# A change to a kernel

A Trainium2 kernel in raw Bass for eight cores. Each change is traced through the code before it is run; then its result is given, and at the end why.

## The inputs

From the reference program:

~~~python
D_MODEL = 2048
BATCH = 8
SEQ = 2048
DEPTH = 1
HEAD_DIM = 128
N_HEADS_A = 8
N_HEADS_B = 8
D_A = N_HEADS_A * HEAD_DIM
D_B = N_HEADS_B * HEAD_DIM
D_MIX = D_A + D_B
IDX_HEADS = 16
IDX_DIM = 64
DSA_TOPK_MAX = 256
MOBA_BLOCK = 256
MOBA_TOPK_MAX = 3
DSA_Q_CHUNK = 64
MOBA_Q_CHUNK = 16
RMS_EPS = 1e-6
NEG_INF = -1e30
COL_WIDTHS = [D_A, D_A, D_A, D_A,
              IDX_HEADS * IDX_DIM, IDX_DIM, IDX_HEADS,
              D_B, D_B, D_B, D_B]
D_IN = sum(COL_WIDTHS)
COL_SPLITS = [int(s) for s in np.cumsum(COL_WIDTHS)[:-1]]
def setup_inputs(seed: int = 0) -> dict:
    key = jax.random.key(seed)
    ks = jax.random.split(key, 12)
    nrm = jax.random.normal
    x = nrm(ks[0], (BATCH, SEQ, D_MODEL), jnp.float32)
    c = nrm(ks[1], (BATCH, D_MODEL), jnp.float32)
    w_ada = nrm(ks[2], (DEPTH, D_MODEL, 3 * D_MODEL), jnp.float32) * (0.5 * D_MODEL ** -0.5)
    b_ada = 0.01 * nrm(ks[3], (DEPTH, 3 * D_MODEL), jnp.float32)
    g_norm = 1.0 + 0.02 * nrm(ks[4], (DEPTH, D_MODEL), jnp.float32)
    w_in = nrm(ks[5], (DEPTH, D_MODEL, D_IN), jnp.float32) * D_MODEL ** -0.5
    q_norm_a = 1.0 + 0.02 * nrm(ks[6], (DEPTH, HEAD_DIM), jnp.float32)
    k_norm_a = 1.0 + 0.02 * nrm(ks[7], (DEPTH, HEAD_DIM), jnp.float32)
    k_norm_idx = 1.0 + 0.02 * nrm(ks[8], (DEPTH, IDX_DIM), jnp.float32)
    q_norm_b = 1.0 + 0.02 * nrm(ks[9], (DEPTH, HEAD_DIM), jnp.float32)
    k_norm_b = 1.0 + 0.02 * nrm(ks[10], (DEPTH, HEAD_DIM), jnp.float32)
    w_out = nrm(ks[11], (DEPTH, D_MIX, D_MODEL), jnp.float32) * D_MIX ** -0.5
    return {"x": x, "c": c, "w_ada": w_ada, "b_ada": b_ada, "g_norm": g_norm, "w_in": w_in,
            "q_norm_a": q_norm_a, "k_norm_a": k_norm_a, "k_norm_idx": k_norm_idx,
            "q_norm_b": q_norm_b, "k_norm_b": k_norm_b, "w_out": w_out}
~~~

## The kernel

This version passes the check below. Parts that the changes do not touch are left out, as marked.

~~~python
import numpy as np
import ml_dtypes
import concourse.bass as bass
import concourse.mybir as mybir
from contextlib import ExitStack
from concourse.bass_utils import run_bass_kernel_spmd
F32 = mybir.dt.float32
BF16 = mybir.dt.bfloat16
U8 = mybir.dt.uint8
AF = mybir.ActivationFunctionType
ALU = mybir.AluOpType
AX = mybir.AxisListType
L = 2048
D = 2048
NB = 16
DIN = 9296
NIT = 14
TOPK = 256
MASKV = -60000.0
EPS = 1e-6
NEG = -1.0e30
QB = ((0, 1024, 2048, 3072), (5200, 6224, 7248, 8272))
UNITS = (8, 9, 10, 11, 12, 13, 14, 15, 0, 1, 2, 3, 4, 5, 6, 7)
GROUPS = ("q0", "q1", "q2", "q3", "k0", "k1", "k2", "k3", "z0", "z1", "v0", "v1", "z2", "z3", "v2", "v3")
LAST_K = (3, 11, 23, 39)
SPAN = (128, 128, 256, 512, 512, 512, 512, 512)
class Sem:
    def __init__(self, name, step=1):
        self.name = name
        self.step = step
        self.handle = None
        self.count = 0
        self.value = {}
    def up(self, *event):
        self.count += self.step
        self.value[event] = self.count
        return self.handle, self.step
    def at(self, *event):
        return self.handle, self.value.get(event, 1)
class Dry:
    def _op(self, *args, **kwargs):
        return self
    then_inc = wait_ge = matmul = transpose = activation = dma_start = memset = max = _op
    tensor_copy = tensor_tensor = tensor_scalar = scalar_tensor_tensor = tensor_reduce = reciprocal = affine_select = _op
def chunks(n, w=512):
    return [(c0, min(w, n - c0)) for c0 in range(0, n, w)]
def mtoff(i):
    return 2048 * i - 64 * i * (i - 1)
def tiles():
    return [(j, i, (max(4 * j, i) - 4 * j) * 128) for j in range(4) for i in range(4 * j + 4)]
TILES = tiles()
def merged(*parts):
    total = [max(sum(c for c, _ in part), 1e-9) for part in parts]
    done = [0.0] * len(parts)
    at = [0] * len(parts)
    while any(at[i] < len(parts[i]) for i in range(len(parts))):
        i = min((i for i in range(len(parts)) if at[i] < len(parts[i])), key=lambda i: (done[i] + parts[i][at[i]][0] / 2) / total[i])
        cost, step = parts[i][at[i]]
        done[i] += cost
        at[i] += 1
        if step is not None:
            yield cost, step
# ... lines 63 to 77 left out
def index_scores(p):
    for tb in (p, 15 - p):
        for ch, (c0, cw) in enumerate(chunks(128 * (tb + 1))):
            cost = 0.06 + cw / 2400.0
            yield cost, ("L", tb, ch, 0)
            yield cost, ("L", tb, ch, 1)
            for h in range(16):
                if h < 14:
                    yield cost, ("L", tb, ch, h + 2)
                yield cost, ("A", tb, ch, h)
        if p < 7:
            yield 0.0, ("DG", p + 1 if tb == p else 14 - p)
def attention(p):
    ahead = 1 if p < 9 else 2
    yield 3.0, None
    for k in range(ahead):
        yield 0.25, ("S", k)
    yield 3.0, None
    for k, (j, i, c0) in enumerate(TILES):
        w = (512 - c0) / 512.0
        if k + ahead < 40:
            yield 0.22 * w + 0.1, ("S", k + ahead)
        yield 0.44 * w, ("PV", k)
        if k == LAST_K[j]:
            yield 1.0, None
            yield 0.0, ("D", j)
            yield 1.5, None
            yield 0.0, ("Y", j)
            if j < 3:
                yield 3.0, None
def bisection(p):
    yield 3.0, None
    yield 3.0, ("R",)
    for k in range(NIT):
        yield 3.6, ("B", k)
    for tb in (p - 1, 16 - p):
        yield 2.0, ("K", tb)
    yield 2.0, None
    for tb in (p - 1, 16 - p):
        for g in range((tb + 8) // 8):
            yield 2.5, ("MT", tb, g)
def gate_columns(p):
    for kh in range(16):
        yield 3.0, ("GA", p - 9, kh)
    yield 3.0, ("GM", p - 9)
def steps(p):
    fill = []
    if p < 16:
        fill = list(projections(p))
    if p < 8:
        fill = list(merged(fill, list(index_scores(p))))
    parts = [fill]
    if p >= 1:
        parts.append(list(attention(p)))
    if 1 <= p <= 8:
        parts.append(list(bisection(p)))
    if 9 <= p <= 12:
        parts.append(list(gate_columns(p)))
    return [step for _, step in merged(*[part for part in parts if part])] + ([("BM", 0), ("BM", 1)] if p < 8 else [])
ORDER = [steps(p) for p in range(17)]
RING = {}
for _p in range(17):
    for _s in ORDER[_p]:
        if _s[0] in ("S", "L", "N", "GT", "BM", "MT", "GM"):
            RING[(_p,) + _s] = len(RING)
LOGIT = {}
CHUNK = {}
for _p in range(8):
    for _s in ORDER[_p]:
        if _s[0] == "L":
            LOGIT[_s[1:]] = len(LOGIT)
        if _s[0] == "A" and _s[3] == 0:
            CHUNK[_s[1:3]] = len(CHUNK)
CHUNKS = list(CHUNK)
BANK = {}
PREV = {}
_user = {}
for _p in range(16):
    for _m in range(16):
        _b = 4 + _m % 2 if _p < 8 else (4, 5, 3)[(16 * (_p - 8) + _m) % 3]
        BANK[_p, _m] = _b
        PREV[_p, _m] = _user.get(_b)
        _user[_b] = (_p, _m)
def build_nc():
    nc = bass.Bass("TRN2", target_bir_lowering=False)
    def dram(n, s, dt=F32, kind="ExternalInput"):
        return nc.dram_tensor(n, s, dt, kind=kind).ap()
# ... lines 165 to 187 left out
    def sb(n, s, dt):
        return es.enter_context(nc.sbuf_tensor(n, s, dt))
    with es:
        hT_t = sb("hT", [128, 16 * 2048], BF16)
        RP_t = [sb("RP%d" % i, [128, 8192], BF16) for i in range(2)]
        W_t = sb("W", [128, 8192], BF16)
        stg_t = [sb("stg%d" % i, [128, 8 * 128], F32) for i in range(2)]
        mask_t = sb("mask", [128, 8704], BF16)
        bmT_t = sb("bmT", [128, 2048], BF16)
        RI = sb("RI", [128, 20480], BF16)
        M = sb("M", [128, 5760], BF16)
        P_t = sb("P", [128, 2048], BF16)
        sqt_t = sb("sqt", [128, 1024], BF16)
        sd = sb("sd", [128, 512], F32)[:, :]
        sd2 = sb("sd2", [128, 512], F32)[:, :]
        cbf = sb("cbf_s", [128, 512], BF16)
        pow2 = sb("pow2_s", [128, 32], F32)
        onesf = sb("onesf", [128, 128], F32)
        ksb = sb("ksb", [128, 8], BF16)[:, :]
        small = sb("small", [128, 432], F32)
        PS = [es.enter_context(nc.psum_tensor("ps%d" % i, [128, 512], F32))[:, :] for i in range(8)]
        acc, o_ps, den_ps = PS[3], PS[6], PS[7]
        hT = hT_t[:, :].rearrange("p (a t) -> p a t", a=16)
        qT, kT, szT = ([t[:, 2048 * r:2048 * (r + 1)] for t in RP_t] for r in range(3))
        vflat = [t[:, 6144:8192] for t in RP_t]
        Vv = [v.rearrange("p (a d) -> p a d", a=16) for v in vflat]
        W = [W_t[:, 2048 * r:2048 * (r + 1)].rearrange("p (a n) -> p a n", a=16) for r in range(4)]
        wwi = W[1][:, :, 0:16]
        stg = [t[:, :].rearrange("p (a n) -> p a n", a=8) for t in stg_t]
        accs = [RI[:, 4352 * i:4352 * (i + 1)].bitcast(F32) for i in range(2)]
        kiT = RI[:, 8704:10752]
        kiT_hi = RI[:, 10752:12800]
        qi = [RI[:, 12800 + 1024 * i:12800 + 1024 * (i + 1)].rearrange("p (a t) -> p a t", a=8) for i in range(2)]
        dgs = [RI[:, 14848 + 2048 * i:14848 + 2048 * (i + 1)].rearrange("p (h n) -> p h n", h=16) for i in range(2)]
        wtok = RI[:, 18944:19456].bitcast(F32).rearrange("p (a h) -> p a h", a=16)
        gtf = RI[:, 19456:19712].bitcast(F32)
        gt = gtf.rearrange("p (a n) -> p a n", a=16)
        m8 = RI[:, 19712:19968].bitcast(F32).rearrange("p (a n) -> p a n", a=16)
        past = RI[:, 19968:20224].bitcast(F32).rearrange("p (a n) -> p a n", a=16)
        mbt = RI[:, 20224:20352]
# ... lines 228 to 247 left out
        Pt = [P_t[:, i * 512:(i + 1) * 512] for i in range(4)]
# ... lines 249 to 251 left out
        ones_bf = cbf[:, 128:256]
# ... lines 253 to 278 left out
        t_ring = Sem("t_ring")
        t_acc = Sem("t_acc")
        t_pv = Sem("t_pv")
# ... lines 282 to 286 left out
        a_ring = Sem("a_ring")
        a_rs = Sem("a_rs")
        a_score = Sem("a_score")
        a_den = Sem("a_den")
        v_mod = Sem("v_mod")
        v_ada = Sem("v_ada")
        v_x = Sem("v_x")
        v_norm = Sem("v_norm")
        v_proj = Sem("v_proj")
        v_dg = Sem("v_dg")
        v_top = Sem("v_top")
        v_mask = Sem("v_mask")
        v_gate = Sem("v_gate")
        v_pm = Sem("v_pm")
        v_y = Sem("v_y")
        v_out = Sem("v_out")
        p_const = Sem("p_const")
        p_cast = Sem("p_cast")
        p_top = Sem("p_top")
        p_wo = Sem("p_wo")
        sems = [d_const, d_c, *d_ada, *d_x, *d_w, *d_qs, *d_qi, *d_ys, d_yr, *d_gada, d_gb, *d_xo, *d_out,
                t_mod, t_x, t_proj, t_ring, t_acc, t_pv, t_out, a_mod, a_x, a_proj, a_sq, a_ring, a_rs, a_score, a_den,
                v_mod, v_ada, v_x, v_norm, v_proj, v_dg, v_top, v_mask, v_gate, v_pm, v_y, v_out, p_const, p_cast, p_top, p_wo]
        def slab(n):
            if n < 8:
                return 4096 + 128 * n, 128, [(W[n % 4], 0, 128)], (("qi", n - 4, 3) if n >= 4 else None)
            if n == 8:
                return 5120, 80, [(W[0][:, :, 0:64], 0, 64), (W[0][:, :, 64:128], 0, 64), (wwi, 64, 80)], ("qi", 5, 3)
            p, i = divmod(n - 9, 4)
            r = (0, 1, 3, 2)[i]
            last = (p - 1, (3, 7, 13, 15)[i]) if p else (("ki", 3), ("wi", 15), ("qi", 7, 3), ("qi", 6, 3))[i]
            u = UNITS[p]
            return QB[u // 8][r] + 128 * (u % 8), 128, [(W[r], 0, 128)], last
        def block_of(tb):
            slot = 0 if tb < 8 else 1
            pair = tb if tb < 8 else 15 - tb
            c0 = 0 if tb < 8 else 128 * (pair + 1)
            return accs[pair % 2][:, c0:c0 + 128 * (tb + 1)], slot, c0
        def released(p, m):
            if PREV[p, m] is None:
                if BANK[p, m] == 3:
                    return a_score.at(*CHUNKS[-1])
                return v_norm.at("ki", 2 + m)
            pp, pm = PREV[p, m]
            g, i = GROUPS[pm][0], int(GROUPS[pm][1])
            if g == "z":
                return a_proj.at("z", pp, i)
            if g == "v":
                return v_proj.at("v", pp, i)
            return v_norm.at(pp, i + (4 if g == "k" else 0))
        def sp(e):
            def load(n):
                c0, ncol, casts, last = slab(n)
                for hf in range(2):
                    if n:
                        e.wait_ge(*p_cast.at(n - 1, hf))
                    e.dma_start(out=stg[hf][:, :, 0:ncol], in_=win_v[:, 8 * hf:8 * hf + 8, c0:c0 + ncol]).then_inc(*d_w[hf].up(n))
            def load_x(tb):
                e.dma_start(out=xs[tb % 8], in_=x_d[tb * 128:(tb + 1) * 128, :]).then_inc(*d_x[tb % 8].up(tb))
            def load_qi(tb):
                slot = 0 if tb < 8 else 1
                e.dma_start(out=qi[slot], in_=qi_v[:, :, tb * 128:(tb + 1) * 128]).then_inc(*d_qi[slot].up(tb))
            e.dma_start(out=c2, in_=c2_d).then_inc(*d_c.up())
            for n in range(32):
                q, r = divmod(n, 8)
                if n >= 8:
                    e.wait_ge(*v_ada.at(n - 8, 1))
                e.dma_start(out=adaw[n % 8], in_=wada_v[:, 2 * r:2 * r + 2, 1024 * q:1024 * (q + 1)]).then_inc(*d_ada[n % 8].up(n))
                if n == 4:
                    for dst, src in ((identf, identf_d), (cbf[:, :], cbf_d), (pow2[:, :], pow2_d), (biasc, biasc_d), (bsh, bsh_d),
                                     (bsc, bsc_d), (g2, g2_d), (gains, gains_d)):
                        e.dma_start(out=dst, in_=src).then_inc(*d_const.up("all"))
                if n in (12, 14, 16, 18):
                    load_x((n - 12) // 2)
# ... lines 361 to 379 left out
            def load_gate(n):
                q, kh = divmod(n, 16)
                if n >= 2:
                    e.wait_ge(*v_ada.at("gate", *divmod(n - 2, 16)))
                e.dma_start(out=gadaw[n % 2], in_=wada_d[kh * 128:(kh + 1) * 128, 4096 + 512 * q:4608 + 512 * q]).then_inc(*d_gada[n % 2].up(n))
# ... lines 385 to 419 left out
            def load_wo(cc):
                for hf in range(2):
                    e.wait_ge(*(p_wo.at(cc - 1, hf) if cc else p_cast.at(72, hf)))
                    e.dma_start(out=stg[hf], in_=wout_v[:, 8 * hf:8 * hf + 8, cc * 128:(cc + 1) * 128]).then_inc(*d_w[hf].up("wo", cc))
            for cc in range(4):
                load_wo(cc)
            for nt in range(64):
                dc, tb = divmod(nt, 16)
                sl = nt % 4
                if nt >= 4:
                    e.wait_ge(*v_out.at(nt - 4))
                else:
                    e.wait_ge(*d_ys[sl].at(7))
# ... lines 433 to 437 left out
        def pool(e):
            e.memset(onesf[:, :], 1.0).then_inc(*p_const.up("ones"))
            e.memset(epsc, EPS).then_inc(*p_const.up("eps"))
            def cast(n):
                c0, ncol, casts, last = slab(n)
                if last is not None:
                    e.wait_ge(*t_proj.at(*last))
                for hf in range(2):
                    e.wait_ge(*d_w[hf].at(n))
                    for dst, s0, s1 in casts:
                        e.tensor_copy(out=dst[:, 8 * hf:8 * hf + 8, :], in_=stg[hf][:, :, s0:s1]).then_inc(*p_cast.up(n, hf))
            for n in range(4):
                cast(n)
            e.wait_ge(*a_x.at("ss", 15))
            e.memset(bmT, 0.0).then_inc(*p_const.up("bmT"))
            e.wait_ge(*t_x.at(3, 15))
            e.wait_ge(*p_const.at("bmT"))
            e.memset(kiT_hi[0:64, :], 0.0).then_inc(*p_const.up("ki_hi"))
            e.wait_ge(*p_const.at("ki_hi"))
            e.memset(kiT[64:128, :], 0.0).then_inc(*p_const.up("ki"))
            e.wait_ge(*p_const.at("ki"))
            e.memset(past, NEG).then_inc(*p_const.up("neg"))
            e.wait_ge(*p_const.at("neg"))
            for n in range(1, 8):
                e.memset(past[:, 2 * n:2 * n + 2, 0:n], 0.0).then_inc(*p_const.up("past"))
            for n in range(4, 13):
                cast(n)
            for p in range(17):
                for s in ORDER[p]:
                    if s[0] == "W":
                        if p < 15:
                            cast(13 + 4 * p + s[1])
                    elif s[0] == "R":
                        for tb in (p - 1, 16 - p):
                            a, slot, c0 = block_of(tb)
                            e.wait_ge(*a_score.at(tb, tb // 4))
                            if tb >= 2:
                                e.wait_ge(*v_top.at("range", tb))
                            e.affine_select(out=a[:, tb * 128:(tb + 1) * 128], in_=a[:, tb * 128:(tb + 1) * 128], pattern=[[-1, 128]],
                                            compare_op=ALU.is_ge, fill=NEG, base=0, channel_multiplier=1).then_inc(*p_top.up(tb))
            e.wait_ge(*t_proj.at(15, 15))
            e.wait_ge(*a_ring.at(RING[12, "GM", 3]))
            for cc in range(16):
                for hf in range(2):
                    e.wait_ge(*d_w[hf].at("wo", cc))
                    e.tensor_tensor(out=wob[:, 8 * hf:8 * hf + 8, cc * 128:(cc + 1) * 128], in0=stg[hf],
                                    in1=gatebc[:, cc * 128:(cc + 1) * 128].unsqueeze(1).to_broadcast([128, 8, 128]),
                                    op=ALU.mult).then_inc(*p_wo.up(cc, hf))
        def act(e):
            e.wait_ge(*d_c.at())
            e.activation(out=sc, in_=c2, func=AF.Silu).then_inc(*a_mod.up("silu"))
            def sum_sq(tb):
                e.wait_ge(*d_x[tb % 8].at(tb))
                if tb:
                    e.wait_ge(*a_x.at("std", tb - 1))
                e.activation(out=xjunk, in_=xs[tb % 8], func=AF.Square, accum_out=ss[:, tb:tb + 1]).then_inc(*a_x.up("ss", tb))
                e.wait_ge(*a_x.at("ss", tb))
                e.activation(out=std[:, tb:tb + 1], in_=ss[:, tb:tb + 1], func=AF.Sqrt, bias=EPS, scale=1.0 / D).then_inc(*a_x.up("std", tb))
            nq = [0]
            def spill_qi(n):
                p, tc = qi_order[n]
                e.wait_ge(*a_proj.at("qi", p, tc))
                e.dma_start(out=qi_d[p, :, tc * 512:(tc + 1) * 512], in_=Pt[n % 4]).then_inc(*d_qs[n % 4].up(n))
            def take_qi(p, tc):
                n = nq[0]
                nq[0] += 1
                e.wait_ge(*t_proj.at("qi", p, tc))
                if n >= 4:
                    e.wait_ge(*d_qs[n % 4].at(n - 4))
                e.activation(out=Pt[n % 4], in_=PS[4 + n % 2], func=AF.Identity).then_inc(*a_proj.up("qi", p, tc))
                if n:
                    spill_qi(n - 1)
            for tb in range(4):
                sum_sq(tb)
            for dh in range(0, 16, 2):
                e.wait_ge(*t_x.at(0, dh))
                e.activation(out=xT0[:, :, dh * 128:(dh + 1) * 128], in_=PS[dh % 4].rearrange("p (t n) -> p t n", t=4),
                             func=AF.Identity).then_inc(*a_x.up("T", dh))
            e.wait_ge(*v_mod.at("A"))
            for G in range(4):
                for dh in range(0, 16, 2):
# ... lines 519 to 531 left out
            def rsqrt(src, ndim, before, done):
                if before is not None:
                    e.wait_ge(*v_norm.at(*before))
                e.activation(out=sd, in_=src, func=AF.Ln, bias=epsc, scale=1.0 / ndim).then_inc(*done)
            e.wait_ge(*p_const.at("eps"))
            for tc in range(4):
                e.wait_ge(*t_proj.at("ki", tc))
                if tc:
                    e.wait_ge(*t_mod.at("kin", tc - 1))
                e.activation(out=sqs[0], in_=PS[4 + tc % 2], func=AF.Square).then_inc(*a_sq.up("ki", tc))
                e.wait_ge(*t_mod.at("kin", tc))
                rsqrt(PS[6 + tc % 2], 64.0, ("ki", tc - 1) if tc else None, a_rs.up("ln", "ki", tc))
                e.wait_ge(*a_rs.at("ln", "ki", tc))
                e.activation(out=sd, in_=sd, func=AF.Exp, scale=-0.5).then_inc(*a_rs.up("ki", tc))
            for p in range(17):
                a = p - 1
                for s in ORDER[p]:
                    if s[0] == "S":
                        k = s[1]
                        j, i, c0 = TILES[k]
                        n = RING[p, "S", k]
                        h = UNITS[a] % 8
                        e.wait_ge(*t_ring.at(n))
                        if k >= 4:
                            e.wait_ge(*t_pv.at(a, k - 4))
                        elif a:
                            e.wait_ge(*t_pv.at(a - 1, k + 36))
                        else:
                            e.wait_ge(*d_qs[k].at(28 + k))
                        for r0 in range(0, 512, SPAN[h]):
                            lo, hi = max(c0, r0), r0 + SPAN[h]
                            if lo < hi:
                                bcol = h * 22 + (i - 4 * j - r0 // 128 + 18)
                                ins = e.activation(out=Pt[k % 4][:, lo:hi], in_=PS[n % 3][:, lo:hi], func=AF.Exp, bias=biasc[:, bcol:bcol + 1], scale=1.0)
                        ins.then_inc(*a_ring.up(n))
                    elif s[0] == "D":
                        j = s[1]
                        e.wait_ge(*t_pv.at(a, LAST_K[j]))
                        if j:
                            e.wait_ge(*v_y.at(a, j - 1))
                        elif a:
                            e.wait_ge(*v_y.at(a - 1, 3))
                        e.activation(out=sd2, in_=den_ps, func=AF.Ln).then_inc(*a_den.up("ln", a, j))
                        e.wait_ge(*a_den.at("ln", a, j))
                        e.activation(out=sd2, in_=sd2, func=AF.Exp, scale=-1.0).then_inc(*a_den.up(a, j))
                    elif s[0] == "H" and s[2] == 1 and s[1] < 8:
                        m = s[1]
                        e.wait_ge(*t_proj.at(p, m))
                        if m >= 2:
                            e.wait_ge(*t_ring.at(RING[p, "N", m - 2]))
                        elif p:
                            e.wait_ge(*t_ring.at(RING[p - 1, "N", m + 6]))
                        else:
                            e.wait_ge(*t_mod.at("kin", 3))
                        e.activation(out=sqs[m % 2], in_=PS[BANK[p, m]], func=AF.Square).then_inc(*a_sq.up(p, m))
                    elif s[0] == "N":
                        m = s[1]
                        n = RING[p, "N", m]
                        e.wait_ge(*t_ring.at(n))
                        rsqrt(PS[n % 3], 128.0, (p, m - 1) if m else ((p - 1, 7) if p else ("ki", 3)), a_ring.up(n))
                        e.wait_ge(*a_ring.at(n))
                        e.activation(out=sd, in_=sd, func=AF.Exp, scale=-0.5).then_inc(*a_rs.up(p, m))
                    elif s[0] == "Z":
                        for tc in (2 * s[1], 2 * s[1] + 1):
                            m = GROUPS.index("z%d" % tc)
                            e.wait_ge(*t_proj.at(p, m))
                            if p >= 2:
                                e.wait_ge(*v_y.at(p - 2, 3))
                            e.activation(out=szT[p % 2][:, tc * 512:(tc + 1) * 512], in_=PS[BANK[p, m]], func=AF.Silu).then_inc(*a_proj.up("z", p, tc))
                    elif s[0] == "L":
                        tb, ch, h = s[1:]
                        n, nl = RING[p, "L", tb, ch, h], LOGIT[tb, ch, h]
                        cw = min(512, 128 * (tb + 1) - 512 * ch)
                        e.wait_ge(*t_ring.at(n))
                        if nl >= 3:
                            e.wait_ge(*t_acc.at(nl - 3))
                        e.activation(out=rts[nl % 3][:, 0:cw], in_=PS[n % 3][:, 0:cw], func=AF.Relu).then_inc(*a_ring.up(n))
                    elif s[0] == "A" and s[3] == 15:
                        tb, ch = s[1:3]
# ... lines 611 to 613 left out
                        if p >= 2:
                            e.wait_ge(*v_mask.at(p - 2))
                            e.wait_ge(*v_mask.at(17 - p))
                        e.activation(out=sa[:, ch * 512:ch * 512 + cw], in_=acc[:, 0:cw], func=AF.Identity).then_inc(*a_score.up(tb, ch))
                    elif s[0] == "GT":
                        n = RING[p, "GT"]
                        e.wait_ge(*t_ring.at(n))
                        if p:
                            e.wait_ge(*v_gate.at(p - 1, "mb"))
                        e.activation(out=gtf, in_=PS[n % 3][:, 0:128], func=AF.Identity).then_inc(*a_ring.up(n))
                    elif s[0] == "BM":
                        g = s[1]
# ... lines 626 to 652 left out
        def dve(e):
            e.wait_ge(*a_mod.at("silu"))
            def accumulate(n):
                q, r = divmod(n, 8)
                part = adas[:, 1024 * q:1024 * (q + 1)]
                e.wait_ge(*d_ada[n % 8].at(n))
                for i in range(2):
                    kh = 2 * r + i
                    if kh:
                        e.wait_ge(*(v_ada.at(n, 0) if i else v_ada.at(n - 1, 1)))
                        e.scalar_tensor_tensor(out=part, in0=adaw[n % 8][:, i, :], scalar=sc[:, kh:kh + 1], in1=part, op0=ALU.mult,
                                               op1=ALU.add).then_inc(*v_ada.up(n, i))
                    else:
                        e.tensor_scalar(out=part, in0=adaw[n % 8][:, 0, :], scalar1=sc[:, 0:1], scalar2=None, op0=ALU.mult).then_inc(*v_ada.up(n, i))
            def scale_x(tb):
                e.wait_ge(*a_x.at("std", tb))
                e.reciprocal(out=rstd[:, tb:tb + 1], in_=std[:, tb:tb + 1]).then_inc(*v_x.up("rstd", tb))
                e.wait_ge(*v_x.at("rstd", tb))
                e.tensor_scalar(out=xs[tb % 8], in0=xs[tb % 8], scalar1=rstd[:, tb:tb + 1], scalar2=None, op0=ALU.mult).then_inc(*v_x.up("xn", tb))
# ... lines 672 to 710 left out
                e.tensor_copy(out=wtok[:, tb, :], in_=PS[6 + tb % 2][:, 0:16]).then_inc(*v_proj.up("wi", tb))
            def build_dg(tb):
                slot = 0 if tb < 8 else 1
                if tb in (0, 15):
                    e.wait_ge(*v_proj.at("wi", 15))
                else:
                    old = tb - 1 if tb < 8 else tb + 1
                    e.wait_ge(*t_acc.at(LOGIT[old, old // 4, 15]))
                e.tensor_tensor(out=dgs[slot], in0=ident_bf.unsqueeze(1).to_broadcast([128, 16, 128]),
                                in1=wtok[:, tb, :].unsqueeze(2).to_broadcast([128, 16, 128]), op=ALU.mult).then_inc(*v_dg.up(tb))
# ... lines 721 to 737 left out
            for p in range(17):
                a = p - 1
                par = p % 2
                for s in ORDER[p]:
                    if s[0] == "N":
# ... lines 743 to 748 left out
                        dst = (qT[par] if n < 4 else kT[par])[:, (n % 4) * 512:(n % 4 + 1) * 512]
                        e.scalar_tensor_tensor(out=dst, in0=PS[BANK[p, n]], scalar=gcol, in1=sd, op0=ALU.mult, op1=ALU.mult).then_inc(*v_norm.up(p, n))
                    elif s[0] == "H" and s[2] == 1 and GROUPS[s[1]][0] == "v":
                        m = s[1]
                        g = int(GROUPS[m][1])
                        e.wait_ge(*t_proj.at(p, m))
                        e.tensor_copy(out=vflat[par][:, g * 512:(g + 1) * 512], in_=PS[BANK[p, m]]).then_inc(*v_proj.up("v", p, g))
                    elif s[0] == "KS":
                        e.wait_ge(*v_norm.at(p, 7))
                        e.tensor_reduce(out=ksum, in_=kT[par].rearrange("p (n s) -> p n s", n=8), axis=AX.X, op=ALU.add).then_inc(*v_gate.up(p, "ksum"))
                        e.wait_ge(*v_gate.at(p, "ksum"))
                        if p:
                            e.wait_ge(*t_ring.at(RING[p - 1, "GT"]))
                        e.tensor_copy(out=ksb, in_=ksum).then_inc(*v_gate.up(p, "ksb"))
                    elif s[0] == "GS":
                        e.wait_ge(*p_const.at("past"))
                        e.wait_ge(*a_ring.at(RING[p, "GT"]))
                        e.tensor_tensor(out=gt, in0=gt, in1=past, op=ALU.add).then_inc(*v_gate.up(p, "gt"))
                        e.wait_ge(*v_gate.at(p, "gt"))
                        for tb in range(NB):
                            e.max(out=m8[:, tb, :], in_=gt[:, tb, :]).then_inc(*v_gate.up(p, "m8", tb))
                        e.wait_ge(*v_gate.at(p, "m8", 15))
                        e.tensor_tensor(out=gt, in0=gt, in1=m8[:, :, 2:3].to_broadcast([128, 16, 8]), op=ALU.is_lt).then_inc(*v_gate.up(p, "lt"))
                        e.wait_ge(*v_gate.at(p, "lt"))
                        if p:
                            e.wait_ge(*t_ring.at(RING[p - 1, "BM", 1]))
                        e.tensor_scalar(out=mbt, in0=gtf, scalar1=MASKV, scalar2=None, op0=ALU.mult).then_inc(*v_gate.up(p, "mb"))
                    elif s[0] == "S" and p >= 9:
                        k = s[1]
                        j, i, c0 = TILES[k]
                        mo = mtoff(i) + (max(4 * j, i) - i) * 128
                        if p == 9 and k == 0:
                            e.wait_ge(*a_ring.at(RING[8, "MT", 8, 1]))
                        e.wait_ge(*a_ring.at(RING[p, "S", k]))
                        e.tensor_tensor(out=Pt[k % 4][:, c0:512], in0=Pt[k % 4][:, c0:512], in1=maskv[:, mo:mo + 512 - c0],
                                        op=ALU.mult).then_inc(*v_pm.up(a, k))
                    elif s[0] == "Y":
                        j = s[1]
                        e.wait_ge(*a_den.at(a, j))
                        e.tensor_tensor(out=sd2, in0=sd2, in1=szT[a % 2][:, j * 512:(j + 1) * 512], op=ALU.mult).then_inc(*v_y.up("w", a, j))
                        if p <= 8:
                            dst = yb[j]
                            if p >= 2:
                                e.wait_ge(*d_ys[j].at(a - 1))
                        else:
                            dst = yTa[:, UNITS[a], j * 512:(j + 1) * 512]
                            if p == 9 and j == 0:
                                for tb in (7, 8):
                                    e.wait_ge(*v_mask.at(tb))
                                    e.wait_ge(*t_ring.at(RING[8, "MT", tb, tb // 8]))
                        e.wait_ge(*v_y.at("w", a, j))
                        e.tensor_tensor(out=dst, in0=o_ps, in1=sd2, op=ALU.mult).then_inc(*v_y.up(a, j))
                    elif s[0] == "DG":
                        build_dg(s[1])
                    elif s[0] == "R":
                        for tb in (p - 1, 16 - p):
                            score_range(tb)
                        for tb in (p - 1, 16 - p):
                            e.wait_ge(*p_top.at(tb))
                        if p >= 2:
                            for tb in (p - 2, 17 - p):
                                e.wait_ge(*t_ring.at(RING[p - 1, "MT", tb, tb // 8]))
                    elif s[0] == "B":
                        k = s[1]
                        pair = [tb for tb in (p - 1, 16 - p) if tb >= 2]
                        for tb in pair:
                            sa, slot, c0 = block_of(tb)
                            r = scr[slot]
                            e.wait_ge(*v_top.at("mid", tb, k - 1))
                            e.tensor_scalar(out=junk[:, c0:c0 + 128 * (tb + 1)], in0=sa, scalar1=r["mid"], scalar2=None,
                                            op0=ALU.is_ge, op1=ALU.add, accum_out=r["cnt"]).then_inc(*v_top.up("cnt", tb, k))
                        for tb in pair:
                            r = scr[0 if tb < 8 else 1]
                            e.wait_ge(*v_top.at("cnt", tb, k))
                            e.tensor_scalar(out=r["uu"], in0=r["cnt"], scalar1=TOPK - 0.5, scalar2=0.5, op0=ALU.is_gt,
                                            op1=ALU.subtract).then_inc(*v_top.up("uu", tb, k))
                        for tb in pair:
                            r = scr[0 if tb < 8 else 1]
                            e.wait_ge(*v_top.at("uu", tb, k))
                            e.scalar_tensor_tensor(out=r["mid"], in0=r["uu"], scalar=r["steps"][:, k:k + 1], in1=r["mid"], op0=ALU.mult,
                                                   op1=ALU.add).then_inc(*v_top.up("mid", tb, k))
                    elif s[0] == "K":
                        tb = s[1]
                        sa, slot, c0 = block_of(tb)
                        r = scr[slot]
                        if tb >= 2:
                            e.wait_ge(*v_top.at("mid", tb, NIT - 1))
                            e.tensor_tensor(out=r["thr"], in0=r["mid"], in1=r["steps"][:, NIT:NIT + 1], op=ALU.subtract).then_inc(*v_top.up("thr", tb))
                        e.wait_ge(*v_top.at("thr", tb))
                        e.tensor_scalar(out=mtok[:, c0:c0 + 128 * (tb + 1)], in0=sa, scalar1=r["thr"], scalar2=None,
                                        op0=ALU.is_ge).then_inc(*v_mask.up(tb))
                    elif s[0] == "GA":
                        q, kh = s[1:]
                        n = 16 * q + kh
                        e.wait_ge(*d_gada[n % 2].at(n))
                        if kh:
                            e.wait_ge(*v_ada.at("gate", q, kh - 1))
                            e.scalar_tensor_tensor(out=gadas, in0=gadaw[n % 2], scalar=sc[:, kh:kh + 1], in1=gadas, op0=ALU.mult,
                                                   op1=ALU.add).then_inc(*v_ada.up("gate", q, kh))
                        else:
                            if q:
                                e.wait_ge(*t_ring.at(RING[p - 1, "GM", q - 1]))
                            e.tensor_scalar(out=gadas, in0=gadaw[n % 2], scalar1=sc[:, 0:1], scalar2=None, op0=ALU.mult).then_inc(*v_ada.up("gate", q, kh))
            for nt in range(64):
# ... lines 853 to 861 left out
        def pe(e):
            def column_sums(q):
                e.wait_ge(*v_ada.at(8 * q + 7, 1))
                for j in range(8 * q, 8 * q + 8):
                    ins = e.matmul(out=PS[6 + j // 16][:, j % 16:j % 16 + 1], lhsT=adas[:, j * 128:(j + 1) * 128], rhs=onesf[:, 0:1], start=True, stop=True)
                ins.then_inc(*t_mod.up("T", q))
# ... lines 868 to 871 left out
            def transposes(G):
                for tb in range(4 * G, 4 * G + 4):
                    e.wait_ge(*v_x.at("xn", tb))
                for dh in range(16):
                    if dh >= 4:
                        e.wait_ge(*(a_x, v_x)[dh % 2].at(G if G else "T", dh - 4))
                    elif G:
                        e.wait_ge(*(a_x, v_x)[dh % 2].at(G - 1 if G > 1 else "T", dh + 12))
                    for tb in range(4 * G, 4 * G + 4):
                        ins = e.transpose(out=PS[dh % 4][:, (tb % 4) * 128:(tb % 4 + 1) * 128], in_=xs[tb % 8][:, dh * 128:(dh + 1) * 128],
                                          identity=identf)
                    ins.then_inc(*t_x.up(G, dh))
            nq = [0]
            def index_query(p, tc):
                n = nq[0]
                nq[0] += 1
                e.wait_ge(*p_cast.at(p, 1))
                if n >= 2:
                    e.wait_ge(*a_proj.at("qi", *qi_order[n - 2]))
                for dh in range(16):
                    ins = e.matmul(out=PS[4 + n % 2], lhsT=W[p % 4][:, dh, :], rhs=hT[:, dh, tc * 512:(tc + 1) * 512], start=(dh == 0), stop=(dh == 15))
                ins.then_inc(*t_proj.up("qi", p, tc))
# ... lines 894 to 927 left out
            def ring(p, *s):
                n = RING[(p,) + s]
                if n >= 3:
                    e.wait_ge(*a_ring.at(n - 3))
                return n, PS[n % 3]
            for p in range(17):
                a = p - 1
                grp = UNITS[a] // 8 if p else 1
                for s in ORDER[p]:
                    if s[0] == "H":
# ... lines 938 to 941 left out
                        if hf == 0:
                            e.wait_ge(*released(p, m))
                            if i == 0:
                                e.wait_ge(*p_cast.at(9 + 4 * p + "qkzv".index(g), 1))
                        if g == "v":
                            for tb in (4 * i + 2 * hf, 4 * i + 2 * hf + 1):
# ... lines 948 to 955 left out
                    elif s[0] == "N":
                        n, bank = ring(p, *s)
                        e.wait_ge(*a_sq.at(p, s[1]))
                        e.matmul(out=bank, lhsT=ones_bf, rhs=sqs[s[1] % 2], start=True, stop=True).then_inc(*t_ring.up(n))
                    elif s[0] == "S":
                        k = s[1]
# ... lines 962 to 964 left out
                        if k == 0:
                            e.wait_ge(*v_norm.at(a, 7))
                        ins = e.matmul(out=bank[:, c0:512], lhsT=kT[a % 2][:, i * 128:(i + 1) * 128], rhs=qT[a % 2][:, tlo * 128:(4 * j + 4) * 128],
                                       start=True, stop=(grp == 0))
                        if grp == 1:
                            b = i // 2
                            gl = max(tlo, 2 * b + 2)
                            diag = i >= 4 * j
                            if gl < 4 * j + 4:
                                if k == 0:
                                    e.wait_ge(*a_ring.at(RING[a, "BM", 1]))
                                ins = e.matmul(out=bank[:, (gl - 4 * j) * 128:512], lhsT=ident_bf[:, b:b + 1].to_broadcast([128, 128]),
                                               rhs=bmT[:, gl * 128:(4 * j + 4) * 128], start=False, stop=not diag)
                            if diag:
                                ins = e.matmul(out=bank[:, (i - 4 * j) * 128:(i - 4 * j + 1) * 128], lhsT=ident_bf, rhs=ctri, start=False, stop=True)
                        ins.then_inc(*t_ring.up(n))
                    elif s[0] == "PV":
                        k = s[1]
                        j, i, c0 = TILES[k]
                        if grp == 0:
                            e.wait_ge(*v_pm.at(a, k))
                        else:
                            e.wait_ge(*a_ring.at(RING[p, "S", k]))
                        if i == 0:
                            if j:
                                e.wait_ge(*v_y.at(a, j - 1))
                            else:
                                e.wait_ge(*v_proj.at("v", a, 3))
                                e.wait_ge(*(v_y.at(a - 1, 3) if a else v_proj.at("wi", 15)))
                        e.matmul(out=o_ps[:, c0:512], lhsT=Vv[a % 2][:, i, :], rhs=Pt[k % 4][:, c0:512], start=(i == 0), stop=(i == 4 * j + 3))
                        e.matmul(out=den_ps[:, c0:512], lhsT=ones_bf, rhs=Pt[k % 4][:, c0:512], start=(i == 0),
                                 stop=(i == 4 * j + 3)).then_inc(*t_pv.up(a, k))
                    elif s[0] == "L":
                        tb, ch, h = s[1:]
                        cw = min(512, 128 * (tb + 1) - 512 * ch)
                        n, bank = ring(p, *s)
                        slot = 0 if tb < 8 else 1
                        if ch == 0 and h == 0:
                            e.wait_ge(*d_qi[slot].at(tb))
                        e.matmul(out=bank[:, 0:cw], lhsT=qi[slot][:, h // 2, :], rhs=(kiT, kiT_hi)[h % 2][:, ch * 512:ch * 512 + cw],
                                 start=True, stop=True).then_inc(*t_ring.up(n))
                    elif s[0] == "A":
                        tb, ch, h = s[1:]
                        cw = min(512, 128 * (tb + 1) - 512 * ch)
                        nl = LOGIT[tb, ch, h]
                        if h == 0:
                            e.wait_ge(*v_dg.at(tb))
                            if CHUNK[tb, ch]:
                                e.wait_ge(*a_score.at(*CHUNKS[CHUNK[tb, ch] - 1]))
                        e.wait_ge(*a_ring.at(RING[p, "L", tb, ch, h]))
                        e.matmul(out=acc[:, 0:cw], lhsT=dgs[0 if tb < 8 else 1][:, h, :], rhs=rts[nl % 3][:, 0:cw], start=(h == 0),
                                 stop=(h == 15)).then_inc(*t_acc.up(nl))
                    elif s[0] == "GT":
                        n, bank = ring(p, *s)
                        e.wait_ge(*v_gate.at(p, "ksb"))
                        for tb in range(NB):
                            ins = e.matmul(out=bank[:, tb * 8:(tb + 1) * 8], lhsT=qT[p % 2][:, tb * 128:(tb + 1) * 128], rhs=ksb, start=True, stop=True)
                        ins.then_inc(*t_ring.up(n))
                    elif s[0] == "BM":
                        n, bank = ring(p, *s)
                        e.wait_ge(*v_gate.at(p, "mb"))
                        for i in range(8):
                            tb = 8 * s[1] + i
                            ins = e.transpose(out=bank[0:8, i * 64:(i + 1) * 64].bitcast(BF16), in_=mbt[:, tb * 8:(tb + 1) * 8], identity=ident_bf)
                        ins.then_inc(*t_ring.up(n))
                    elif s[0] == "MT":
                        tb, g = s[1:]
                        n, bank = ring(p, *s)
                        c0 = 0 if tb < 8 else 128 * (16 - tb)
                        e.wait_ge(*v_mask.at(tb))
                        for i in range(8 * g, min(8 * g + 8, tb + 1)):
                            ins = e.transpose(out=bank[:, (i - 8 * g) * 64:(i - 8 * g + 1) * 64].bitcast(BF16),
                                              in_=mtok[:, c0 + i * 128:c0 + (i + 1) * 128], identity=ident_bf)
                        ins.then_inc(*t_ring.up(n))
                    elif s[0] == "GM":
                        q = s[1]
                        n, bank = ring(p, *s)
                        e.wait_ge(*v_ada.at("gate", q, 15))
                        e.wait_ge(*d_gb.at())
                        e.matmul(out=bank, lhsT=onesf[:, :], rhs=gadas, start=True, stop=False)
                        e.matmul(out=bank, lhsT=onesf[0:1, :], rhs=gatebc[0:1, q * 512:(q + 1) * 512], start=False, stop=True).then_inc(*t_ring.up(n))
            e.wait_ge(*v_y.at(15, 3))
            e.wait_ge(*d_yr.at("all"))
            for nt in range(64):
# ... lines 1049 to 1059 left out
        for s in sems:
            s.count = 0
            s.handle = es.enter_context(nc.semaphore(s.name))
# ... lines 1063 to 1069 left out
def _consts():
    identf = np.eye(128, dtype=np.float32)
    pow2 = np.tile((2.0 ** -(np.arange(32) + 1.0)).astype(np.float32)[None, :], (128, 1))
# ... lines 1073 to 1110 left out
_NC_CACHE = {}
def kernel(**inputs):
    if "nc" not in _NC_CACHE:
        _NC_CACHE["nc"] = build_nc()
    nc = _NC_CACHE["nc"]
    maps = _in_maps(inputs)
    res = run_bass_kernel_spmd(nc, maps, core_ids=list(range(8)))
    out = np.stack([np.asarray(r["out"], np.float32) for r in res.results], axis=0)
    return out
~~~

## The check

Each version is built for the chip and then run in the instruction-level simulator with its race detector on. The run must end, and the outputs must be finite and agree with the reference within bounds. A version can fail by a data race, a semaphore race, a deadlock, NaN or inf, wrong values, a read of memory that it has not written, or a refusal by the build. The simulator fills memory that was never written with NaN and refuses most reads of bytes that still belong to an earlier tile.

## Change 1, to the kernel above

~~~diff
--- before.py
+++ after.py
@@ -98,13 +98,15 @@
         if k + ahead < 40:
             yield 0.22 * w + 0.1, ("S", k + ahead)
         yield 0.44 * w, ("PV", k)
-        if k == LAST_K[j]:
-            yield 1.0, None
-            yield 0.0, ("D", j)
-            yield 1.5, None
-            yield 0.0, ("Y", j)
-            if j < 3:
-                yield 3.0, None
+        for jj in range(4):
+            if k == min(LAST_K[jj] + (4 if jj else 3), 39):
+                if jj == 3:
+                    yield 3.0, None
+                yield 0.9, ("DS", jj)
+                yield 1.0, None
+                yield 0.0, ("D", jj)
+                yield 1.5, None
+                yield 0.0, ("Y", jj)
 def bisection(p):
     yield 3.0, None
     yield 3.0, ("R",)
@@ -138,7 +140,7 @@
 RING = {}
 for _p in range(17):
     for _s in ORDER[_p]:
-        if _s[0] in ("S", "L", "N", "GT", "BM", "MT", "GM"):
+        if _s[0] in ("S", "L", "N", "GT", "BM", "MT", "GM", "DS"):
             RING[(_p,) + _s] = len(RING)
 LOGIT = {}
 CHUNK = {}
@@ -203,10 +205,11 @@
         cbf = sb("cbf_s", [128, 512], BF16)
         pow2 = sb("pow2_s", [128, 32], F32)
         onesf = sb("onesf", [128, 128], F32)
+        dacc = sb("dacc", [128, 512], F32)[:, :]
         ksb = sb("ksb", [128, 8], BF16)[:, :]
         small = sb("small", [128, 432], F32)
         PS = [es.enter_context(nc.psum_tensor("ps%d" % i, [128, 512], F32))[:, :] for i in range(8)]
-        acc, o_ps, den_ps = PS[3], PS[6], PS[7]
+        acc, o_ps = PS[3], PS[6:8]
         hT = hT_t[:, :].rearrange("p (a t) -> p a t", a=16)
         qT, kT, szT = ([t[:, 2048 * r:2048 * (r + 1)] for t in RP_t] for r in range(3))
         vflat = [t[:, 6144:8192] for t in RP_t]
@@ -304,9 +307,10 @@
         p_cast = Sem("p_cast")
         p_top = Sem("p_top")
         p_wo = Sem("p_wo")
+        p_den = Sem("p_den")
         sems = [d_const, d_c, *d_ada, *d_x, *d_w, *d_qs, *d_qi, *d_ys, d_yr, *d_gada, d_gb, *d_xo, *d_out,
                 t_mod, t_x, t_proj, t_ring, t_acc, t_pv, t_out, a_mod, a_x, a_proj, a_sq, a_ring, a_rs, a_score, a_den,
-                v_mod, v_ada, v_x, v_norm, v_proj, v_dg, v_top, v_mask, v_gate, v_pm, v_y, v_out, p_const, p_cast, p_top, p_wo]
+                v_mod, v_ada, v_x, v_norm, v_proj, v_dg, v_top, v_mask, v_gate, v_pm, v_y, v_out, p_const, p_cast, p_top, p_wo, p_den]
         def slab(n):
             if n < 8:
                 return 4096 + 128 * n, 128, [(W[n % 4], 0, 128)], (("qi", n - 4, 3) if n >= 4 else None)
@@ -467,6 +471,23 @@
                     if s[0] == "W":
                         if p < 15:
                             cast(13 + 4 * p + s[1])
+                    elif s[0] == "S":
+                        k = s[1]
+                        j, i, c0 = TILES[k]
+                        u = p - 1
+                        if p >= 9:
+                            e.wait_ge(*v_pm.at(u, k))
+                        else:
+                            e.wait_ge(*a_ring.at(RING[p, "S", k]))
+                        if i:
+                            e.wait_ge(*p_den.at(u, k - 1))
+                            e.tensor_tensor(out=dacc[:, c0:512], in0=dacc[:, c0:512], in1=Pt[k % 4][:, c0:512], op=ALU.add).then_inc(*p_den.up(u, k))
+                        else:
+                            if j:
+                                e.wait_ge(*t_ring.at(RING[p, "DS", j - 1]))
+                            elif u:
+                                e.wait_ge(*t_ring.at(RING[p - 1, "DS", 3]))
+                            e.tensor_copy(out=dacc, in_=Pt[k % 4]).then_inc(*p_den.up(u, k))
                     elif s[0] == "R":
                         for tb in (p - 1, 16 - p):
                             a, slot, c0 = block_of(tb)
@@ -554,8 +575,10 @@
                         e.wait_ge(*t_ring.at(n))
                         if k >= 4:
                             e.wait_ge(*t_pv.at(a, k - 4))
+                            e.wait_ge(*p_den.at(a, k - 4))
                         elif a:
                             e.wait_ge(*t_pv.at(a - 1, k + 36))
+                            e.wait_ge(*p_den.at(a - 1, k + 36))
                         else:
                             e.wait_ge(*d_qs[k].at(28 + k))
                         for r0 in range(0, 512, SPAN[h]):
@@ -566,13 +589,14 @@
                         ins.then_inc(*a_ring.up(n))
                     elif s[0] == "D":
                         j = s[1]
-                        e.wait_ge(*t_pv.at(a, LAST_K[j]))
+                        n = RING[p, "DS", j]
+                        e.wait_ge(*t_ring.at(n))
                         if j:
                             e.wait_ge(*v_y.at(a, j - 1))
                         elif a:
                             e.wait_ge(*v_y.at(a - 1, 3))
-                        e.activation(out=sd2, in_=den_ps, func=AF.Ln).then_inc(*a_den.up("ln", a, j))
-                        e.wait_ge(*a_den.at("ln", a, j))
+                        e.activation(out=sd2, in_=PS[n % 3], func=AF.Ln).then_inc(*a_ring.up(n))
+                        e.wait_ge(*a_ring.at(n))
                         e.activation(out=sd2, in_=sd2, func=AF.Exp, scale=-1.0).then_inc(*a_den.up(a, j))
                     elif s[0] == "H" and s[2] == 1 and s[1] < 8:
                         m = s[1]
@@ -797,7 +821,8 @@
                                     e.wait_ge(*v_mask.at(tb))
                                     e.wait_ge(*t_ring.at(RING[8, "MT", tb, tb // 8]))
                         e.wait_ge(*v_y.at("w", a, j))
-                        e.tensor_tensor(out=dst, in0=o_ps, in1=sd2, op=ALU.mult).then_inc(*v_y.up(a, j))
+                        e.wait_ge(*t_pv.at(a, LAST_K[j]))
+                        e.tensor_tensor(out=dst, in0=o_ps[j % 2], in1=sd2, op=ALU.mult).then_inc(*v_y.up(a, j))
                     elif s[0] == "DG":
                         build_dg(s[1])
                     elif s[0] == "R":
@@ -986,14 +1011,18 @@
                         else:
                             e.wait_ge(*a_ring.at(RING[p, "S", k]))
                         if i == 0:
-                            if j:
-                                e.wait_ge(*v_y.at(a, j - 1))
+                            if j >= 2:
+                                e.wait_ge(*v_y.at(a, j - 2))
                             else:
                                 e.wait_ge(*v_proj.at("v", a, 3))
-                                e.wait_ge(*(v_y.at(a - 1, 3) if a else v_proj.at("wi", 15)))
-                        e.matmul(out=o_ps[:, c0:512], lhsT=Vv[a % 2][:, i, :], rhs=Pt[k % 4][:, c0:512], start=(i == 0), stop=(i == 4 * j + 3))
-                        e.matmul(out=den_ps[:, c0:512], lhsT=ones_bf, rhs=Pt[k % 4][:, c0:512], start=(i == 0),
+                                e.wait_ge(*(v_y.at(a - 1, j + 2) if a else v_proj.at("wi", 15)))
+                        e.matmul(out=o_ps[j % 2][:, c0:512], lhsT=Vv[a % 2][:, i, :], rhs=Pt[k % 4][:, c0:512], start=(i == 0),
                                  stop=(i == 4 * j + 3)).then_inc(*t_pv.up(a, k))
+                    elif s[0] == "DS":
+                        j = s[1]
+                        n, bank = ring(p, *s)
+                        e.wait_ge(*p_den.at(a, LAST_K[j]))
+                        e.matmul(out=bank, lhsT=onesf[:, :], rhs=dacc, start=True, stop=True).then_inc(*t_ring.up(n))
                     elif s[0] == "L":
                         tb, ch, h = s[1:]
                         cw = min(512, 128 * (tb + 1) - 512 * ch)
~~~

### Trace

1. The diff, in order.
- `attention`: D and Y of group j move from k = LAST_K[j] to min(LAST_K[j]+3, 39) for j = 0, and to +4 for later j. That gives k = 6, 15, 27, 39, with a new ring step `("DS", jj)` of cost 0.9 before each.
- `RING`: "DS" joins the ring of three banks PS[0..2].
- `dacc`: a new [128,512] F32 SBUF tensor. `o_ps` becomes PS[6:8] and `den_ps` goes.
- `p_den`: one new semaphore, added to `sems`.
- Pool: for each "S", a copy or add of Pt into dacc.
- Act: "S" also waits on p_den of k-4. "D" reads PS[n%3] and increments a_ring.
- DVE "Y": waits on t_pv and reads o_ps[j%2].
- PE: PV uses alternating banks, the den matmul is removed, and a DS matmul onesf × dacc is added.

2. Is there room for dacc? Printed bytes per partition: hT 65536, RP 32768, W 16384, stg 8192, mask 17408, bmT 4096, RI 40960, M 11520, P 4096, sqt 2048, sd and sd2 4096, cbf 1024, pow2 128, onesf 512, ksb 16, small 1728. The sum is 210512, and dacc makes it 212560. The Trainium skill's SBUF page gives about 208 KiB usable, which is 212992. A few hundred bytes remain, if the omitted lines hold only views. One more semaphore is small against the 256 on the core, of which some are reserved.

3. Are the new operands legal? Pool reads and writes SBUF only (Pt bf16, dacc fp32), so the rule that GpSimd cannot touch PSUM is kept. The DS matmul is fp32 on both sides, N = 512, one bank, start and stop both set. The DVE product has one PSUM input, o_ps[j%2]. All legal.

4. Who writes dacc before its first read? Tile k = 0 (j = 0, i = 0, c0 = 0) does `e.tensor_copy(out=dacc, in_=Pt[k % 4])` over the full width. Later diagonal tiles add to [c0:512], whose bytes exist. Each add waits on `p_den.at(u, k - 1)`, which also orders the Q7 cores. The next group's copy waits for t_ring of DS j-1, so the matmul has finished reading. For p ≥ 9 Pool waits on v_pm, hence reads the masked Pt. Data closes.

5. Are the two output banks released properly? j = 0 waits v_y(a-1, 2), j = 1 waits v_y(a-1, 3), and j = 2 and 3 wait v_y(a, 0) and v_y(a, 1). Bank j%2 matches each time. At a = 0 the wait on v_proj "wi",15 covers both PS[6] and PS[7], since DVE copies 14 and 15 in order. Y now waits `t_pv.at(a, LAST_K[j])`, replacing the order formerly inherited through D. Closed.

6. Is Pt safe from overwriting? Act's S for k ≥ 4 waits for both t_pv(k-4) and p_den(k-4), and PE and Pool are its readers. Across units k+36 is used for both. Closed for memory, but this wait adds an edge from Act to Pool that needs tracing for cycles.

7. Cycle through S16. Take p = 1..7, where ahead = 1. At k = 15 attention yields S16, PV15, DS1. Act's S16 waits `p_den.at(a, 12)`. Pool's k = 12 is j = 2, i = 0, so it waits `t_ring.at(RING[p, "DS", j - 1])`, that is DS1. PE's DS1 goes through `ring`, which waits `a_ring.at(n - 3)`. With nothing between, n-3 is an entry before S16 and the chain ends. With two other ring entries between S16 and DS1, n-3 is S16 itself: PE waits Act, Act waits Pool, Pool waits PE. The same holds for S28 and DS2.

8. Can two entries fall there? `merged` interleaves by fraction of cost midpoints. The attention total is 6.25 + 11.3 (S) + 14.96 (PV) + 13.6 + 3, about 49.1. From the S16 midpoint to the DS1 midpoint is 0.16 + 0.44 + 0.45 = 1.05, or 2.1 % of the order. For p < 8 the fill holds `index_scores`, with five chunks of 16 L steps, so 80 L entries, plus the 8 N entries. 2.1 % of 88 is about 1.9 on average, over two such gaps in each of seven values of p. Costs in `projections` are omitted, so no single gap is fixed exactly, but a count of two or more somewhere is very likely.

9. A second place: the gap from DS to D. Act's consumer of the DS bank is no longer a step of its own name. The a_ring increment for DS is made at "D", which `attention` yields after `yield 1.0, None`. Suppose the merged order is DS (n), L (n+1), L (n+2), L (n+3), D. PE at n+3 waits a_ring(n), made by D. Act, in queue order, handles the three L first, and the third waits `t_ring.at(n+3)`, which PE has not issued. Neither moves. The strict FIFO the skill states for ScalarE leaves no way around.

10. How many ring entries lie between DS and D? From the DS midpoint to D is 0.45 + 1.0 = 1.45, or 2.95 % of the order. Times 88 gives about 2.6 on average, and three suffice. At a chunk start L0, L1 and L2 arrive together, and after that L and A mostly alternate, so five neighbouring index steps can hold three L. There are four such gaps per p for p = 1..7, 28 in all. All 28 staying at two or fewer is hard to believe with a mean of 2.6, though the exact list needs the omitted `projections`. The old D read den_ps, outside the ring, so this 1.0 of slack held no ring slot.

11. For p ≥ 9 ahead = 2, and S16, PV14, S17, PV15, DS1 leave room for no other ring entry: one N or GM between S16 and DS1 makes n-3 equal S16. DVE's mask step also sits behind S16. With eight N entries per p this is another possible stop, later in the run.

12. Are the increments themselves ordered? a_ring is incremented by Act alone and p_den by Pool alone, each with a step of one. No wait can be met by a different engine's increment. No semaphore race is visible.

13. Weighing: memory, banks and operands close; space closes by a few hundred bytes on the printed lines. The open fault is the ring discipline. DS holds a ring slot whose release is placed after other ring users on Act, and Act's S can wait on a later DS. The dense L entries at p = 1..7 should complete a cycle of PE, Act and, for S16, Pool. The forecast is a deadlock early in the attention phases, subject to the unseen projection costs.

Verdict before the run: it deadlocks (chance of passing: 14 in 100).

### Result

The version deadlocked.

~~~text
DeadlockException: Deadlock detected!
simulate(): machine quiescent with 5 timeline(s) still parked — deadlock:
  Core 0: ACT waits for PL, PL waits for PE, PE waits for ACT.
  Core 0: ACT is stuck at I-17660 (EventSemaphore, just before kernel.py:588): p_den (Sem173) is 12 and must be >= 13. PL I-28066 (TensorCopy, kernel.py:490) would add 1, but comes 1 instruction after I-28065, where PL is stuck; 627 more instructions would add to it.
  Core 0: PL is stuck at I-28065 (EventSemaphore, just before kernel.py:490): t_ring (Sem145) is 151 and must be >= 152. PE I-2594 (Matmult, kernel.py:1025) would add 1, but comes 2 instructions after I-2592, where PE is stuck; 1372 more instructions would add to it.
  Core 0: PE is stuck at I-2592 (EventSemaphore, just before kernel.py:1025): a_ring (Sem153) is 148 and must be >= 149. ACT I-17664 (Activation, kernel.py:588) would add 1, but comes 4 instructions after I-17660, where ACT is stuck; 1375 more instructions would add to it.
  Core 0: DVE is stuck at I-24532 (EventSemaphore, just before kernel.py:774): a_rs (Sem154) is 21 and must be >= 22. ACT I-17669 (Activation, kernel.py:617) would add 1, but comes 9 instructions after I-17660, where ACT is stuck; 114 more instructions would add to it.
  Core 0: SP is stuck at I-30542 (EventSemaphore, just before kernel.py:419): v_y (Sem167) is 2 and must be >= 4. DVE I-24549 (TensorTensor, kernel.py:812) would add 1, but comes 17 instructions after I-24532, where DVE is stuck; 125 more instructions would add to it.
~~~

## Trying a fix

Step 7: at unit 0, S16 needs `p_den` 13, Pool's k = 12 copy needs `t_ring` 152 (DS1), and PE's DS1 needs `a_ring` 149 (S16). Cure: DS before that copy in every engine's order. Step 9's delayed bank release, likewise open, moves to the DS step.

~~~diff
--- before.py
+++ after.py
@@ -98,4 +98,6 @@
         if k + ahead < 40:
             yield 0.22 * w + 0.1, ("S", k + ahead)
+        if k - 1 in LAST_K:
+            yield 0.9, ("DS", LAST_K.index(k - 1))
         yield 0.44 * w, ("PV", k)
         for jj in range(4):
@@ -103,7 +105,7 @@
                 if jj == 3:
                     yield 3.0, None
-                yield 0.9, ("DS", jj)
+                if jj == 3:
+                    yield 0.9, ("DS", jj)
                 yield 1.0, None
-                yield 0.0, ("D", jj)
                 yield 1.5, None
                 yield 0.0, ("Y", jj)
@@ -472,5 +474,5 @@
                         if p < 15:
                             cast(13 + 4 * p + s[1])
-                    elif s[0] == "S":
+                    elif s[0] == "PV":
                         k = s[1]
                         j, i, c0 = TILES[k]
@@ -588,5 +590,5 @@
                                 ins = e.activation(out=Pt[k % 4][:, lo:hi], in_=PS[n % 3][:, lo:hi], func=AF.Exp, bias=biasc[:, bcol:bcol + 1], scale=1.0)
                         ins.then_inc(*a_ring.up(n))
-                    elif s[0] == "D":
+                    elif s[0] == "DS":
                         j = s[1]
                         n = RING[p, "DS", j]
~~~

Pool now adds at PV, so DS falls between the add of LAST_K[j] and the next group's copy. S(m) waits on the add of m-4, also earlier, even with ahead = 2. Act frees the DS bank in ring order, and Y(j-1) still precedes DS(j). On the printed lines every new wait looks backwards. Space and semaphore counts stay the same. The left-out SP and projection lines could still hide a forward wait, which seems unlikely. Chance of passing: 87 in 100.

The patched version passed the check.

The run confirms that the patched order ends with sound outputs; it was not run on a chip. The patch cures the fault. It gives up the slack between DS and Act's Ln, and Pool now takes each add at PV. The two output banks and the late Y stay. No hunk was tested alone, so the need for the earlier bank release rests on step 9. The forecast's word on SP and projections guessed at left-out lines.

## Why change 1 failed

The rule comes from the code: the engines walk one `ORDER`, so a wait on an earlier step is safe, and a wait on a later step deadlocks when that later step, or work queued before it on its engine, needs the waiter. Change 1's Pool copy, made at S12, waits on DS1, which stands later. S16 waits on that copy, and DS1 needs S16's ring slot. Before the change, denominators sat in `den_ps`, outside the three-bank ring, and from k = 4 on Act's S waited for its Pt slot only on PE's earlier `t_pv`. Step 9's rule is that a ring slot be released at its own step. A chip would hang too: the waits can never be met, and the Trainium skill names unsatisfiable semaphore waits as a hang.

The trace in hindsight. Step 7 decided it with the exact cycle, and the message confirms it at p = 1. Step 6 leaves out one accessor of Pt: for p ≥ 9 DVE multiplies it by the mask in place; PE and Pool both wait on that step's `v_pm`, so the conclusion stands. Steps 8 and 10 estimated gap counts, because the costs in `projections` are left out; the result settles that one gap held two entries. Step 9's fault was not seen in a run; the patched version lacks it, since Act now frees the bank at DS. Step 11's stop for p ≥ 9 was not seen either, and the new placement removes it: DS1 comes at k = 12, before S16 at k = 14. Its eight N entries per p hold only up to p = 15, since at p = 16 the fill is empty.

To carry over. When a new step takes a slot of a shared three-bank ring and other engines wait on its result, check that no step earlier in the common order, including a look-ahead score tile, waits directly or through Pool on that later step while the later step's ring wait, or work queued before it on its engine, needs the earlier one. Also check that the slot is released at the step that takes it, or with at most two other ring entries between the two.
